# A change to a kernel

A Trainium2 kernel in Tile. Each change is traced through the code before it is run; then its result is given, and at the end why.

## The inputs

From the reference program:

~~~python
D_MODEL = 1024
BATCH = 1
SEQ = 512
DEPTH = 2
SB_HEADS = 4
SB_DIM = 64
DIFF_HEADS = 4
DIFF_QK_DIM = 64
DIFF_V_DIM = 2 * DIFF_QK_DIM
MLA_HEADS = 4
MLA_NOPE = 64
MLA_ROPE = 32
MLA_V = 64
MLA_Q_RANK = 256
MLA_KV_RANK = 128
MIX_WIDTH = SB_HEADS * SB_DIM + DIFF_HEADS * DIFF_V_DIM + MLA_HEADS * MLA_V
W_IN_SPLITS = (
    SB_HEADS * SB_DIM,
    SB_HEADS * SB_DIM,
    SB_HEADS * SB_DIM,
    DIFF_HEADS * 2 * DIFF_QK_DIM,
    DIFF_HEADS * 2 * DIFF_QK_DIM,
    DIFF_HEADS * DIFF_V_DIM,
    MLA_Q_RANK,
    MLA_KV_RANK,
    MLA_ROPE,
)
W_IN_COLS = sum(W_IN_SPLITS)
D_FF = 2816
PLE_DIM = 256
ROPE_THETA = 500000.0
PARTIAL_ROT = DIFF_QK_DIM // 4
Q_BLOCK = 128
EPS = 1e-6
kernel_name = 'hybrid_sb_diff_mla_macaron_trunk'
_drawn_inputs = setup_inputs
def setup_inputs(seed: int = 0) -> dict:
    key = jax.random.key(seed)
    ks = jax.random.split(key, 32)
    f32 = jnp.float32
    def w(k, shape, fan_in):
        return jax.random.normal(k, shape, f32) * (fan_in ** -0.5)
    def gain(k, shape):
        return 1.0 + 0.02 * jax.random.normal(k, shape, f32)
    L, D = DEPTH, D_MODEL
    return {
        'x': jax.random.normal(ks[0], (BATCH, SEQ, D), f32),
        'p': jax.random.normal(ks[1], (DEPTH, BATCH, SEQ, PLE_DIM), f32),
        'positions': jnp.broadcast_to(jnp.arange(SEQ, dtype=jnp.int32), (BATCH, SEQ)),
        'norm_ffn1': gain(ks[2], (L, D)),
        'w_ffn1_gu': w(ks[3], (L, D, 2 * D_FF), D),
        'w_ffn1_down': w(ks[4], (L, D_FF, D), D_FF),
        'norm_mix': gain(ks[5], (L, D)),
        'w_in': w(ks[6], (L, D, W_IN_COLS), D),
        'mla_q_norm': gain(ks[7], (L, MLA_Q_RANK)),
        'mla_w_uq': w(ks[8], (L, MLA_Q_RANK, MLA_HEADS * (MLA_NOPE + MLA_ROPE)), MLA_Q_RANK),
        'mla_kv_norm': gain(ks[9], (L, MLA_KV_RANK)),
        'mla_w_ukv': w(ks[10], (L, MLA_KV_RANK, MLA_HEADS * (MLA_NOPE + MLA_V)), MLA_KV_RANK),
        'diff_lambda_q1': 0.1 * jax.random.normal(ks[11], (L, DIFF_QK_DIM), f32),
        'diff_lambda_k1': 0.1 * jax.random.normal(ks[12], (L, DIFF_QK_DIM), f32),
        'diff_lambda_q2': 0.1 * jax.random.normal(ks[13], (L, DIFF_QK_DIM), f32),
        'diff_lambda_k2': 0.1 * jax.random.normal(ks[14], (L, DIFF_QK_DIM), f32),
        'diff_subln': gain(ks[15], (L, DIFF_V_DIM)),
        'w_out': w(ks[16], (L, MIX_WIDTH, D), MIX_WIDTH),
        'norm_ffn2': gain(ks[17], (L, D)),
        'w_ffn2_gu': w(ks[18], (L, D, 2 * D_FF), D),
        'w_ffn2_down': w(ks[19], (L, D_FF, D), D_FF),
        'norm_ple': gain(ks[20], (L, D)),
        'w_ple_gate': w(ks[21], (L, D, D), D),
        'w_ple_proj': w(ks[22], (L, PLE_DIM, D), PLE_DIM),
        'norm_final': gain(ks[23], (D,)),
    }
def setup_inputs(seed=0):
    import zlib
    import numpy as np
    out = dict(_drawn_inputs(seed))
    spreads = {}
    factors = {'norm_ffn1': 4.646,
     'mla_q_norm': 8.0,
     'mla_kv_norm': 8.0,
     'diff_subln': 15.041,
     'norm_ffn2': 6.753,
     'norm_ple': 64.0,
     'norm_final': 8.46}
    for name, (base, spread) in spreads.items():
        noise = np.random.default_rng([zlib.crc32(name.encode()), seed]).standard_normal(out[name].shape)
        drawn = base * np.exp(spread * noise) if base else spread * noise
        out[name] = __import__('jax').numpy.asarray(drawn.astype(out[name].dtype))
    for name, factor in factors.items():
        out[name] = (out[name] * factor).astype(out[name].dtype)
    return out
~~~

## The kernel

This version passes the check below. Parts that the changes do not touch are left out, as marked.

~~~python
import math
import numpy as np
import concourse.bass as bass
import concourse.bacc as bacc
import concourse.tile as tile
from concourse import mybir
from concourse.bass_utils import run_bass_kernel_spmd
F32 = mybir.dt.float32
F32R = mybir.dt.float32r
I32 = mybir.dt.int32
AF = mybir.ActivationFunctionType
ALU = mybir.AluOpType
AX = mybir.AxisListType
PSUM = bass.MemoryType.PSUM
P = 128
S = 512
D = 1024
KD = D // P
# ... lines 19 to 32 left out
def _chunk_plan():
    plan = []
    def ffn(n):
        for lo, hi in HALVES:
            for j in range(lo, hi):
                plan.append((('g', n, j), KD * P))
                plan.append((('v', n, j), KD * P))
            for m in range(KD):
                plan.append((('dn', n, lo, m, 0), 6 * P))
                plan.append((('dn', n, lo, m, 1), 5 * P))
    ffn(1)
    for c in range(4):
        plan.append((('in', c * P), KD * P))
    for k0, k1 in ((0, 3), (3, 6), (6, 8)):
        plan.append((('sv', k0, k1), (k1 - k0) * 288))
    for k0 in range(0, KD, 2):
        plan.append((('dv', k0, k0 + 2), 2 * 512))
    for h in range(4):
        if h == 2:
            for c in range(3):
# ... lines 53 to 63 stand in the diff
        for m in range(0, KD, step):
            plan.append((('out', k0, k1, m, m + step), 1024))
    ffn(2)
    for m in range(KD):
        plan.append((('pg', m), KD * P))
    return plan
PLAN = _chunk_plan()
WCOLS = sum(c for _, c in PLAN)
def _layer_weights(z, l):
    def kt(w):
        return w.reshape(-1, P, w.shape[1]).transpose(1, 0, 2)
    gu = {1: kt(z['w_ffn1_gu'][l]), 2: kt(z['w_ffn2_gu'][l])}
    dn = {1: kt(z['w_ffn1_down'][l]), 2: kt(z['w_ffn2_down'][l])}
    order = np.concatenate([np.arange(0, 8), np.arange(16, 40), np.arange(8, 16), np.arange(40, 64)])
# ... lines 78 to 81 left out
    uq = z['mla_w_uq'][l].reshape(256, 4, 96)
    rot = uq[:, :, 64:].reshape(256, 2, 2, 2, 16).transpose(0, 1, 3, 2, 4)
    uq = kt(np.concatenate([uq[:, :, :64].reshape(256, 256), rot.reshape(256, 128)], axis=1))
    ukv = z['mla_w_ukv'][l].reshape(P, 4, 128)
    ukv = np.concatenate([ukv[:, :, :64].reshape(P, 256), ukv[:, :, 64:].reshape(P, 256)], axis=1)
    sv = np.concatenate([win[:, :, 512:768], win[:, :, 2688:2720]], axis=2)
    parts = []
    for key, cols in PLAN:
# ... lines 90 to 93 left out
        elif t == 'dn':
            _, n, lo, m, half = key
            k0, k1 = (lo, lo + 6) if half == 0 else (lo + 6, lo + 11)
            w = dn[n][:, k0:k1, m * P:(m + 1) * P]
        elif t == 'in':
            w = win[:, :, key[1]:key[1] + P]
        elif t == 'sv':
            w = sv[:, key[1]:key[2]]
        elif t == 'dv':
            w = win[:, key[1]:key[2], 1792:2304]
        elif t == 'uq':
            w = uq
        elif t == 'ukv':
            w = ukv
        elif t == 'out':
            _, k0, k1, m0, m1 = key
            w = wout[:, k0:k1, m0 * P:m1 * P]
# ... lines 111 to 114 left out
        parts.append(np.ascontiguousarray(w).reshape(-1))
        assert parts[-1].size == P * cols, key
    return np.concatenate(parts)
GAINS = (('norm_ffn1', 8), ('norm_mix', 8), ('norm_ffn2', 8), ('norm_ple', 8),
         ('mla_q_norm', 2), ('mla_kv_norm', 1), ('diff_subln', 1))
# ... lines 120 to 179 left out
    def start(self, engine, outs, ins):
        return max([self.now[engine]] + [self.ready(a, engine) for a in ins]
                   + [self.free.get(self.name(a), 0.0) for a in outs])
    def run(self, engine, cost, outs, ins, after=0.0):
# ... lines 184 to 189 left out
class Meter:
    def __init__(self, eng, clock, name):
        self.eng, self.clock, self.name = eng, clock, name
    def __getattr__(self, method):
        f = getattr(self.eng, method)
        def call(*args, **kw):
            r = f(*args, **kw)
            aps = [(k, v) for k, v in list(enumerate(args)) + list(kw.items()) if hasattr(v, 'tensor')]
# ... lines 198 to 221 left out
class Norm:
# ... lines 223 to 225 left out
    def take(self, k):
        b = self.b
        if self.operands:
            if k % 4 == 0:
                self.xh, self.xl = b.quad(name='xh'), b.quad(name='xl')
            xh, xl = self.xh[:, k % 4], self.xl[:, k % 4]
            b.split(xh, xl, b.res[k], b.gain(self.name, self.l, k))
            self.x.append((xh, xl))
        sq = b.t2(name='sq')
        b.nc.scalar.activation(sq, b.res[k], AF.Square)
        if self.ss is None:
            self.ss = sq
        else:
            b.nc.vector.tensor_tensor(out=self.ss, in0=self.ss, in1=sq, op=ALU.add)
    def rstd(self):
        return self.b.rsqrt(self.b.colsum([self.ss]), D)
SETS = {AF.Silu: 'silu_and_others', AF.Sin: 'silu_and_others', AF.Sigmoid: 'sigmoid_and_others',
# ... lines 243 to 249 stand in the diff
        self.bare = tc.nc
        pool = lambda name, bufs, **kw: ctx.enter_context(tc.tile_pool(name=name, bufs=bufs, **kw))
        self.const = pool('const', 1)
        self.wp = pool('wp', 2)
        self.quads = pool('quads', 10)
        self.temps = pool('temps', 26)
        self.stage = pool('stage', 10)
        self.act_set, self.act_load, self.act_users = None, None, []
        self.small = pool('small', 24)
        self.ps = pool('ps', BANKS['bank'], space=PSUM)
        self.ps2 = pool('ps2', BANKS['bank2'], space=PSUM)
        self.any_bank = 0
        self.slots = {kind: [None] * n for kind, n in BANKS.items()}
        self.held = {kind: set() for kind in BANKS}
        self.chunks = [(l, key, cols) for l in range(depth) for key, cols in PLAN]
        self.offs, o = [], 0
        for l in range(depth):
            o = 0
            for _, cols in PLAN:
                self.offs.append(o)
                o += P * cols
        self.fetched, self.loaded, self.next_fetch, self.next_load, self.next_use = {}, {}, 0, 0, 0
    def t2(self, shape=(P, S), dt=F32, name='t2'):
        return self.temps.tile(list(shape), dt, name=name, tag='t2')
    def quad(self, shape=(P, 4, S), dt=F32R, name='q8'):
        return self.quads.tile(list(shape), dt, name=name, tag='q8')
    def sm(self, w=1, name='sm'):
        return self.small.tile([P, w], F32, name=name, tag='sm')
# ... lines 278 to 289 left out
    def slot(self, kind):
        used = self.nc.clock.used
        return min((used.get(n, 0.0), i) for i, n in enumerate(self.slots[kind]) if n not in self.held[kind])
    def bank(self, name='bank', kind='bank', hold=False):
        ps = (self.ps if kind == 'bank' else self.ps2).tile([P, S], F32, name=name, tag=kind)
        t, i = self.slot(kind)
        self.slots[kind][i] = ps.tensor.name
        self.nc.clock.free[ps.tensor.name] = t + 0.13
        if hold:
            self.held[kind].add(ps.tensor.name)
        return ps
    def bank2(self, name='bank', hold=False):
        return self.bank(name, 'bank2', hold)
    def done(self, ps):
        for held in self.held.values():
            held.discard(ps.tensor.name)
    @staticmethod
    def at_once(steps):
        while True:
# ... lines 309 to 312 left out
    def room(self, kind):
        while len(self.held[kind]) >= BANKS[kind]:
            yield 'blocked'
        yield from self.after(self.slot(kind)[0] + 0.13)
    def when(self, *aps):
        yield from self.after(max(self.nc.clock.ready(a) for a in aps))
# ... lines 319 to 321 left out
    def either(self, name='bank'):
        self.any_bank = (self.any_bank + 1) % 8
        return self.bank(name) if (self.any_bank + 1) * BANKS['bank'] // 8 > self.any_bank * BANKS['bank'] // 8 \
            else self.bank2(name)
# ... lines 326 to 331 left out
    def copy(self, out, in_, scale=None):
        nc = self.nc
        if self.lighter(out, in_) == 'ACT':
            if scale is None:
                nc.scalar.copy(out=out, in_=in_)
            else:
                nc.scalar.activation(out, in_, AF.Copy, scale=scale)
        elif scale is None:
            nc.vector.tensor_copy(out, in_)
        else:
            nc.vector.tensor_scalar(out, in_, scale, None, op0=ALU.mult)
    def st2(self, dt=F32, name='st'):
        return self.stage.tile([P, S], dt, name=name, tag='st')
    def move(self, out, in_):
        self.nc.sync.dma_start(out=out.bitcast(F32), in_=in_.bitcast(F32))
        self.nc.clock.run('DMA', 0.65, [out], [in_], 2.0)
# ... lines 348 to 353 left out
    def weights(self, l, key, ahead=2):
# ... lines 355 to 371 left out
        mm(ps, wh, xh, start=start, stop=False)
        mm(ps, wh, xl, start=False, stop=False)
        mm(ps, wl, xh, start=False, stop=stop)
    def split(self, hi, lo, src, scale=None):
        nc = self.nc
        self.copy(hi, src, scale)
        if scale is None:
            nc.vector.tensor_tensor(out=lo, in0=src, in1=hi.bitcast(F32), op=ALU.subtract)
        else:
            nc.vector.scalar_tensor_tensor(lo, src, scale, hi.bitcast(F32), op0=ALU.mult, op1=ALU.subtract)
    def colsum(self, tiles, bank=None):
        ps = (bank or self.bank)('sum')
        for i, t in enumerate(tiles):
            self.nc.tensor.matmul(ps, self.ones, t, start=i == 0, stop=i == len(tiles) - 1)
        return ps
    def rsqrt_steps(self, ps, n):
        nc = self.nc
        x, y, t = self.t2(name='rx'), self.t2(name='ry'), self.t2(name='rt')
        nc.scalar.activation(x, ps, AF.Identity, scale=1.0 / n, bias=self.eps)
        self.act(y, x, AF.Ln)
        self.act(y, y, AF.Exp, scale=-0.5)
        nc.scalar.activation(t, y, AF.Square)
        yield from self.when(t)
        nc.vector.tensor_tensor(out=t, in0=t, in1=x, op=ALU.mult)
        nc.vector.tensor_scalar(t, t, -0.5, 1.5, op0=ALU.mult, op1=ALU.add)
        nc.vector.tensor_tensor(out=x, in0=y, in1=t, op=ALU.mult)
        return x
    def rsqrt(self, ps, n):
        return self.at_once(self.rsqrt_steps(ps, n))
    def gain(self, name, l, k):
        c = GCOL[name, l] + k
        return self.gains[:, c:c + 1]
# ... lines 404 to 413 left out
        self.ident = cst[:, 8:8 + P]
# ... lines 415 to 441 left out
        self.rope_d, self.rope_m = tabs
# ... lines 443 to 461 left out
    def sincos(self, pos, inv):
# ... lines 463 to 468 left out
        for scale in (2.0 ** 11, 1.0):
# ... lines 470 to 472 left out
            for i, c in enumerate(pc):
                if i < 2:
                    v.scalar_tensor_tensor(r, n, -c, r, op0=ALU.mult, op1=ALU.add)
                elif first:
                    v.tensor_scalar(lo, n, -c, None, op0=ALU.mult)
                    first = False
                else:
                    v.scalar_tensor_tensor(lo, n, -c, lo, op0=ALU.mult, op1=ALU.add)
# ... lines 481 to 483 left out
        s, c = self.t2(name='sin'), self.t2(name='cos')
        self.act(s, r, AF.Sin)
        nc.scalar.activation(t, r, AF.Abs)
        v.tensor_scalar(t, t, -1.0, math.pi / 2.0, op0=ALU.mult, op1=ALU.add)
        self.act(c, t, AF.Sin)
        return s, c
    def ffn(self, l, n, norm, nxt, hook=None):
        nc = self.nc
        x, r = norm.x, None
        for half, (lo, hi) in enumerate(HALVES):
            hid = []
            for q in range(3):
                w = min(4, hi - lo - 4 * q)
                hh, hl = self.quad(name='hh'), self.quad(name='hl')
                hid += [(hh[:, i], hl[:, i]) for i in range(w)]
            for j in range(lo, hi):
                banks = []
                for t in 'gv':
                    wh, wl = self.weights(l, (t, n, j))
                    ps = self.either(t)
                    for k in range(KD):
                        c = slice(k * P, (k + 1) * P)
                        self.mm3(ps, wh[:, c], wl[:, c], x[k][0], x[k][1], k == 0, k == KD - 1)
                    banks.append(ps)
                if r is None:
                    r = norm.rstd()
                g, s, v = self.t2(name='g'), self.t2(name='s'), self.t2(name='v')
                nc.vector.tensor_tensor(out=g, in0=banks[0], in1=r, op=ALU.mult)
                self.act(s, g, AF.Silu)
                nc.vector.tensor_tensor(out=v, in0=banks[1], in1=r, op=ALU.mult)
                nc.vector.tensor_tensor(out=v, in0=v, in1=s, op=ALU.mult)
                self.split(hid[j - lo][0], hid[j - lo][1], v)
                if hook and half == 0 and j == lo + 2:
                    hook()
            for m in range(KD):
                ps = self.either('dn')
                k = 0
                for part in range(2):
                    wh, wl = self.weights(l, ('dn', n, lo, m, part))
                    for i in range(6 - part):
                        c = slice(i * P, (i + 1) * P)
                        self.mm3(ps, wh[:, c], wl[:, c], hid[k][0], hid[k][1], k == 0, k == 10)
                        k += 1
                nc.vector.scalar_tensor_tensor(self.res[m], ps, 0.5, self.res[m], op0=ALU.mult, op1=ALU.add)
                if half == 1:
                    nxt.take(m)
    def proj_t(self, l, key, x, box):
        yield from self.room('bank')
        wh, wl = self.weights(l, key)
        yield from self.when(wh, wl)
        ps = self.bank('pt')
        for k in range(KD):
            c = slice(k * P, (k + 1) * P)
            self.mm3(ps, wh[:, c], wl[:, c], x[k][0], x[k][1], k == 0, k == KD - 1)
            if k % 2:
# ... lines 539 to 547 stand in the diff
                    ts = slice(t * P, (t + 1) * P)
                    xh, xl = x[k][0][:, ts], x[k][1][:, ts]
                    mm = self.nc.tensor.matmul
# ... lines 551 to 581 stand in the diff
        yield from self.when(qs, khh, kll)
        yield from self.room('bank2')
        ps = self.bank2('sc', hold=True)
        q0 = qt * P
        o = ps[:, 0:S - q0]
        self.nc.tensor.matmul(o, qs[:, q0:q0 + P], khh[:, q0:], start=True, stop=False)
        self.nc.tensor.matmul(o, qs[:, q0:q0 + P], kll[:, q0:], start=False, stop=True)
        return o
    def transposed(self, at, qt, a):
        nb = 4 - qt
        yield from self.when(a)
        yield from self.room('bank2')
        ps = self.bank2('tr')
        for b in range(nb):
            self.nc.tensor.transpose(ps[:, b * P:(b + 1) * P], a[:, b * P:(b + 1) * P], self.ident)
        src = ps[:, 0:nb * P].rearrange('p (b q) -> p b q', b=nb)
        sl = (slice(None), slice(qt, 4), slice(qt * P, (qt + 1) * P))
        self.copy(at[sl], src)
    def weighted(self, ps, at, v):
        for kt in (3, 2, 1, 0):
            n = (kt + 1) * P
            self.nc.tensor.matmul(ps[:, 0:n], v(kt), at[:, kt, 0:n], start=kt == 3, stop=kt == 0)
    def rotate_quads(self, ps, tabs, c=None):
        nc = self.nc
        sw = self.t2(name='rs')
        c = self.t2(name='rc') if c is None else c
        for g in range(0, P, 32):
            nc.scalar.copy(out=sw[g:g + 32], in_=ps[g ^ 32:(g ^ 32) + 32])
        nc.vector.tensor_tensor(out=c, in0=ps, in1=tabs[0], op=ALU.mult)
        nc.vector.tensor_tensor(out=sw, in0=sw, in1=tabs[1], op=ALU.mult)
        nc.vector.tensor_tensor(out=c, in0=c, in1=sw, op=ALU.add)
        return c
    def masked(self, ps, n, scale):
        z, nm = self.st2(name='e')[:, 0:n], self.sm(name='nm')
        self.nc.vector.tensor_tensor_reduce(out=z, in0=ps, in1=self.m_incl[:, 0:n], scale=-scale, scalar=3.0e38,
                                            op0=ALU.add, op1=ALU.min, accum_out=nm)
        self.done(ps)
# ... lines 619 to 625 stand in the diff
            t = self.t2(name='lat')
            nc.vector.tensor_tensor(out=t, in0=box[0], in1=st['r'], op=ALU.mult)
            cq.append(t)
# ... lines 629 to 648 stand in the diff
        yield from self.when(*wq, *wk)
        yield from self.room('bank')
        ps = self.bank('kpe')
        for t in range(4):
            nc.tensor.transpose(ps[:, t * P:(t + 1) * P], st['pe'][:, t], self.ident)
        self.rotate_quads(ps, self.rope_m, lq[:, 3])
        yield 'go'
        for m in (2, 0, 1):
            yield from self.room('bank')
            ps = self.bank('uq')
            for k in range(2):
                c = slice(k * 384 + m * P, k * 384 + (m + 1) * P)
                self.mm3(ps, wq[0][:, c], wq[1][:, c], cn[k][0], cn[k][1], k == 0, k == 1)
            if m == 2:
                self.rotate_quads(ps, self.rope_m, lq[:, m])
            else:
                self.copy(lq[:, m], ps)
            yield 'go'
        for m in range(2):
            yield from self.room('bank')
            ps = self.bank('uk')
            c = slice(m * P, (m + 1) * P)
            self.mm3(ps, wk[0][:, c], wk[1][:, c], cn[2][0], cn[2][1], True, True)
            self.copy(lk[:, m], ps)
            yield 'go'
        st['vm'] = self.quad((P, 4, 256), F32, name='vm')
        for t in range(4):
            yield from self.room('bank')
            ps = self.bank('uv')
            ts = slice(t * P, (t + 1) * P)
            mm = nc.tensor.matmul
            mm(ps[:, 0:256], cn[2][0][:, ts], wk[0][:, 256:512], start=True, stop=False)
            mm(ps[:, 0:256], cn[2][0][:, ts], wk[1][:, 256:512], start=False, stop=False)
            mm(ps[:, 0:256], cn[2][1][:, ts], wk[0][:, 256:512], start=False, stop=True)
            self.copy(st['vm'][:, t], ps[:, 0:256])
            yield 'go'
        st['lat'] = lq, lk
    def latent_ops(self, h, lat):
        lq, lk = lat
        pair, odd = h // 2, h % 2
        rows = slice(64 * odd, 64 * odd + 64)
        a, b = (slice(0, 64), slice(64, P))
        q, k = self.t2(name='qlat'), self.t2(name='klat')
        self.move(q[a], lq[rows, pair])
        self.move(q[b], lq[64 * pair:64 * pair + 64, 2])
        self.move(k[a], lk[rows, pair])
        self.move(k[b], lq[rows, 3])
        return q, k
    def diff_qk(self, l, h, x, st):
        out = []
        for c, stack in ((768, self.stack_q), (1280, self.stack_k)):
            box = []
            yield from self.proj_t(l, ('in', c + h * P), x, box)
            out.append(stack(self.rotate_quads(box[0], st['rope'])))
        st['diff', h] = list(zip(*out))
    def out_proj(self, l, k0, k1, mixed, nxt=None):
        step = 8 // (k1 - k0)
        for m0 in range(0, KD, step):
            wh, wl = self.weights(l, ('out', k0, k1, m0, m0 + step))
            for m in range(m0, m0 + step):
                yield from self.room('bank')
                ps = self.bank('wo')
                for k in range(k0, k1):
                    yield from self.when(wh, wl, *mixed[k])
                    o = ((k - k0) * step + m - m0) * P
                    c = slice(o, o + P)
                    self.mm3(ps, wh[:, c], wl[:, c], mixed[k][0], mixed[k][1], k == k0, k == k1 - 1)
                    yield 'go'
                self.nc.vector.tensor_tensor(out=self.res[m], in0=ps, in1=self.res[m], op=ALU.add)
                if nxt:
                    nxt.take(m)
    def ple_proj(self, l, st):
        pin = []
        for k in range(2):
            t = self.t2(name='pin')
            self.nc.gpsimd.dma_start(out=t, in_=self.a['pT'][l, k * P:(k + 1) * P, :])
            ph, pl = self.t2(dt=F32R, name='ph'), self.t2(dt=F32R, name='pl')
            self.split(ph, pl, t)
            pin.append((ph, pl))
        st['ple'] = []
        for m0 in range(0, KD, 4):
            wh, wl = self.weights(l, ('pp', m0, m0 + 4))
            for m in range(4):
                yield from self.room('bank')
                yield from self.when(wh, wl, *pin[0], *pin[1])
                ps = self.bank('pp')
                for k in range(2):
                    c = slice((k * 4 + m) * P, (k * 4 + m + 1) * P)
                    self.mm3(ps, wh[:, c], wl[:, c], pin[k][0], pin[k][1], k == 0, k == 1)
                t = self.t2(name='ppj')
                self.copy(t, ps)
                st['ple'].append(t)
                yield 'go'
    def sb_stage(self, st, h, qt):
        nc = self.nc
        n = S - qt * P
        z = yield from self.scores(st['sb'][h], qt)
        nc.vector.tensor_tensor(out=z[:, 0:P], in0=z[:, 0:P], in1=self.m_strict, op=ALU.add)
        run, beta = self.st2(name='run')[:, 0:n], self.st2(name='beta')[:, 0:n]
        self.act(run, z, AF.Sigmoid, scale=-0.125)
        self.act(beta, z, AF.Sigmoid, scale=0.125)
        self.done(z)
        yield from self.when(run)
        nc.vector.tensor_tensor_scan(run, run, run, 1.0, ALU.mult, ALU.min)
        yield from self.when(beta)
        nc.vector.tensor_tensor(out=beta[:, 1:n], in0=beta[:, 1:n], in1=run[:, 0:n - 1], op=ALU.mult)
        st['weights', 'sb', h, qt] = beta
    def diff_stage(self, st, l, h, qt):
        nc = self.nc
        n = S - qt * P
        z = []
        for c in range(2):
            ps = yield from self.scores(st['diff', h][c], qt)
            z.append(self.masked(ps, n, 0.125))
        sm, r = self.sm(2, name='sum'), self.sm(2, name='rec')
        for c, (e, nm) in enumerate(z):
            yield from self.when(e, nm)
            self.act(e, e, AF.Exp, scale=-1.0, bias=nm, accum_out=sm[:, c:c + 1])
        (e0, _), (e1, _) = z
        yield from self.when(sm)
        nc.vector.reciprocal(r, sm)
        nc.vector.tensor_tensor(out=r[:, 1:2], in0=r[:, 1:2], in1=self.lam[:, l:l + 1], op=ALU.mult)
        yield from self.when(r)
        self.copy(e1, e1, r[:, 1:2])
        yield from self.when(e1)
        nc.vector.scalar_tensor_tensor(e0, e0, r[:, 0:1], e1, op0=ALU.mult, op1=ALU.subtract)
        st['weights', 'df', h, qt] = e0
    def mla_stage(self, st, h, qt):
        nc = self.nc
        q0 = qt * P
        n = S - q0
        q, k = st['ops', h]
        yield from self.when(q, k)
        yield from self.room('bank2')
        ps = self.bank2('msc', hold=True)[:, 0:n]
        nc.tensor.matmul(ps, q[:, q0:q0 + P], k[:, q0:], start=True, stop=True)
        e, nm = self.masked(ps, n, 96.0 ** -0.5)
        yield from self.when(e, nm)
        sm, r = self.sm(name='sum'), self.sm(name='rec')
        self.act(e, e, AF.Exp, scale=-1.0, bias=nm, accum_out=sm)
        yield from self.when(sm)
        nc.vector.reciprocal(r, sm)
        yield from self.when(r)
# ... lines 792 to 798 stand in the diff
        ps = st['av']
        rows = slice(64 * (h % 2), 64 * (h % 2) + 64)
        self.weighted(ps[rows], at, lambda kt: st[v][:, kt, 64 * h:64 * h + 64])
        if h % 2 == 1:
            mh, ml = self.t2(dt=F32R, name='mh'), self.t2(dt=F32R, name='ml')
            self.split(mh, ml, ps)
# ... lines 805 to 811 stand in the diff
        o, sq = self.t2(name='do'), self.t2(name='dsq')
        self.copy(o, ps)
        yield from self.when(o)
        self.nc.scalar.activation(sq, o, AF.Square)
        st['do'].append((o, sq))
    def diff_norm(self, st, l):
        nc = self.nc
        while len(st['do']) < 4:
            yield 'blocked'
        yield from self.when(*(sq for _, sq in st['do']))
        yield from self.room('bank2')
        ps = self.bank2('dss')
        for h in range(4):
            nc.tensor.matmul(ps, self.select[:, 96 - 32 * h:96 - 32 * h + P], st['do'][h][1], start=h == 0, stop=h == 3)
        rr = yield from self.rsqrt_steps(ps, P)
        yield from self.when(rr)
        for h in range(4):
            o = st['do'][h][0]
            yield from self.room('bank2')
            ps = self.bank2('drr')
            nc.tensor.matmul(ps, self.spread[:, h], rr, start=True, stop=True)
            nc.vector.tensor_tensor(out=o, in0=o, in1=ps, op=ALU.mult)
            mh, ml = self.t2(dt=F32R, name='mh'), self.t2(dt=F32R, name='ml')
            self.split(mh, ml, o, self.sub_gain[:, l:l + 1])
            st['mixed'][2 + h] = (mh, ml)
            yield 'go'
    def until(self, gen, mark):
        for y in gen:
# ... lines 840 to 847 stand in the diff
            for t in threads:
                if wait.get(t, 0.0) > now['PE']:
                    continue
                y = next(t, 'end')
                if y == 'end':
                    threads.remove(t)
                    break
                if y == 'blocked':
                    continue
                if y == 'go':
                    break
                wait[t] = y
                if y <= now['PE']:
                    break
            else:
                times = [wait[t] for t in threads if wait.get(t, 0.0) > now['PE']]
                assert times, 'no thread can go on'
                now['PE'] = min(times)
# ... lines 866 to 918 stand in the diff
                        yield 'blocked'
                    stage = self.diff_stage(st, l, h, qt)
                else:
                    while 'lat' not in st:
                        yield 'blocked'
                    for i in range(min(h + 2, 4) if qt == 3 else 0):
                        if ('ops', i) not in st:
                            st['ops', i] = self.latent_ops(i, st['lat'])
                    stage = self.mla_stage(st, h, qt)
                under_way.append((kind, h, qt))
                self.spawn(stage, scores)
                yield 'go'
        def values():
            for kind, h, qt in stages:
                while ('weights', kind, h, qt) not in st:
                    yield 'blocked'
                if qt == 3:
                    at = self.quad(dt=F32, name='at')
                yield from self.transposed(at, qt, st.pop(('weights', kind, h, qt)))
                under_way.pop(0)
                yield 'go'
                if qt == 0:
                    if kind == 'df':
                        finish = self.diff_finish(st, h, at)
                    else:
                        finish = self.join_heads(st, h, at, 'vs' if kind == 'sb' else 'vm', 0 if kind == 'sb' else 6)
# ... lines 945 to 962 stand in the diff
            yield from self.ple_proj(l, st)
            while any(k not in st['mixed'] for k in (6, 7)):
# ... lines 965 to 970 stand in the diff
        nc = self.nc
        x, r = norm.x, None
        for m in range(KD):
            wh, wl = self.weights(l, ('pg', m))
            ps = self.either('pg')
            for k in range(KD):
                c = slice(k * P, (k + 1) * P)
                self.mm3(ps, wh[:, c], wl[:, c], x[k][0], x[k][1], k == 0, k == KD - 1)
            if r is None:
                r = norm.rstd()
            t = self.t2(name='gate')
            nc.vector.tensor_tensor(out=t, in0=ps, in1=r, op=ALU.mult)
            self.act(t, t, AF.Sigmoid)
            nc.vector.tensor_tensor(out=t, in0=t, in1=proj[m], op=ALU.mult)
            nc.vector.tensor_tensor(out=self.res[m], in0=t, in1=self.res[m], op=ALU.add)
            nxt.take(m)
    def final(self, norm):
        nc = self.nc
        r = norm.rstd()
        for k in range(KD):
            t = self.t2(name='fin')
            nc.vector.scalar_tensor_tensor(t, self.res[k], self.gain('norm_final', 0, k), r, op0=ALU.mult,
                                           op1=ALU.mult)
            nc.sync.dma_start(out=self.out[k * P:(k + 1) * P, :], in_=t)
    def run(self):
        norm = lambda name, l, **kw: Norm(self, name, l, **kw)
        self.setup()
        n1 = norm('norm_ffn1', 0)
        for k in range(KD):
            n1.take(k)
        for l in range(self.depth):
            nm, n2, npl = (norm(n, l) for n in ('norm_mix', 'norm_ffn2', 'norm_ple'))
# ... lines 1003 to 1005 left out
            n1 = norm('norm_ffn1', l + 1) if l + 1 < self.depth else norm('norm_final', 0, operands=False)
# ... lines 1007 to 1012 left out
def kernel(**inputs):
# ... lines 1014 to 1016 left out
    aps = {k: nc.dram_tensor(f'in_{k}', v.shape, mybir.dt.from_np(v.dtype), kind='ExternalInput').ap()
           for k, v in arrays.items()}
    out = nc.dram_tensor('out', (D, S), F32, kind='ExternalOutput').ap()
# ... lines 1020 to 1023 left out
~~~

## The check

Each version is built for the chip and then run in the instruction-level simulator with its race detector on. The run must end, and the outputs must be finite and agree with the reference within bounds. A version can fail by a data race, a semaphore race, a deadlock, NaN or inf, wrong values, a read of memory that it has not written, or a refusal by the build. The simulator fills memory that was never written with NaN and refuses most reads of bytes that still belong to an earlier tile. Tile gives a tile its slot at its first write; tiles of one tag take their slots in the order in which the code first writes them, while other ready work may be reordered; a deadlock over slots is found when the kernel is built. The race detector takes semaphore waits and drains, with what follows from them, as order. Queue order serves between TensorE's matmuls and transposes, except in the row-tile case below; on another engine it does not order a compute instruction's write after an earlier compute instruction's read, whatever the distance. It also counts as data races, when nothing orders them, two engines on one PSUM bank and 32-partition quadrant, reads included; two matmuls from different row tiles of one tiling mode into one bank and quadrant; and two Pool instructions in which different Q7 cores both read or both write the same 16 partitions, the cores being counted from each operand's start partition. A wait on an engine's compute instruction covers its earlier compute instructions. Most reads of SBUF or PSUM bytes last written under another tensor's name are refused, padding included.

## Change 1, to the kernel above

~~~diff
--- before.py
+++ after.py
@@ -53,11 +53,10 @@
                 plan.append((('in', 2304 + c * P), KD * P))
         plan.append((('in', 768 + h * P), KD * P))
         plan.append((('in', 1280 + h * P), KD * P))
+    plan.append((('uq',), 2 * 384))
+    plan.append((('ukv',), 512))
     for k0, k1 in ((0, 2), (2, 6), (6, 8)):
         step = 8 // (k1 - k0)
-        if k0 == 2:
-            plan.append((('uq',), 2 * 384))
-            plan.append((('ukv',), 512))
         if k0 == 6:
             for m in range(0, KD, 4):
                 plan.append((('pp', m, m + 4), 2 * 4 * P))
@@ -243,7 +242,7 @@
         AF.Exp: 'natural_log_exp_and_others', AF.Ln: 'natural_log_exp_and_others'}
 BIAS = 0.5
 WINDOW = 4
-BANKS = {'bank': 3, 'bank2': 5}
+BANKS = {'bank': 4, 'bank2': 4}
 class Body:
     def __init__(self, tc, ctx, a, out, depth=DEPTH):
         self.tc, self.nc, self.a, self.out, self.depth = tc, Engines(tc.nc), a, out, depth
@@ -539,9 +538,13 @@
                 yield 'go'
         box.append(ps)
     def proj_n(self, l, keys, x, n):
-        banks = [self.either('pn') for _ in range(4)]
+        while self.held['bank']:
+            yield 'blocked'
+        yield from self.room('bank')
+        banks = [self.bank('pn', hold=True) for _ in range(4)]
         for key in keys:
             wh, wl = self.weights(l, key)
+            yield from self.when(wh, wl)
             for k in range(key[1], key[2]):
                 c = slice((k - key[1]) * n, (k - key[1] + 1) * n)
                 for t in range(4):
@@ -551,31 +554,33 @@
                     mm(banks[t][:, 0:n], xh, wh[:, c], start=k == 0, stop=False)
                     mm(banks[t][:, 0:n], xh, wl[:, c], start=False, stop=False)
                     mm(banks[t][:, 0:n], xl, wh[:, c], start=False, stop=k == KD - 1)
+                    if t % 2:
+                        yield 'go'
         return banks
     def stack_q(self, q):
         qh, ql = self.t2(dt=F32R, name='qh'), self.t2(dt=F32R, name='ql')
         self.split(qh, ql, q)
-        out = []
-        for h in range(2):
-            rows = slice(64 * h, 64 * h + 64)
-            qs = self.t2(dt=F32R, name='qs')
-            self.move(qs[0:64], qh[rows])
-            self.move(qs[64:128], ql[rows])
-            out.append(qs)
+        out = [self.t2(dt=F32R, name='qs') for _ in range(2)]
+        def move():
+            yield from self.when(qh, ql)
+            for h in range(2):
+                rows = slice(64 * h, 64 * h + 64)
+                self.move(out[h][0:64], qh[rows])
+                self.move(out[h][64:128], ql[rows])
+        self.spawn(move())
         return out
     def stack_k(self, k):
         parts = self.t2(dt=F32R, name='kh'), self.t2(dt=F32R, name='kl')
         self.split(parts[0], parts[1], k)
-        out = []
-        for h in range(2):
-            rows = slice(64 * h, 64 * h + 64)
-            dup = []
-            for p in parts:
-                t = self.t2(dt=F32R, name='kdup')
-                self.move(t[0:64], p[rows])
-                self.move(t[64:128], p[rows])
-                dup.append(t)
-            out.append(dup)
+        out = [[self.t2(dt=F32R, name='kdup') for _ in parts] for _ in range(2)]
+        def move():
+            yield from self.when(*parts)
+            for h in range(2):
+                rows = slice(64 * h, 64 * h + 64)
+                for t, p in zip(out[h], parts):
+                    self.move(t[0:64], p[rows])
+                    self.move(t[64:128], p[rows])
+        self.spawn(move())
         return out
     def scores(self, st, qt):
         qs, (khh, kll) = st
@@ -619,7 +624,7 @@
         return z, nm
     def latents(self, l, x, st):
         nc = self.nc
-        cq, cn, sums = [], [], []
+        cq, sums = [], []
         for c in range(3):
             box = []
             yield from self.proj_t(l, ('in', 2304 + c * P), x, box)
@@ -629,20 +634,28 @@
             sq = self.t2(name='sq')
             nc.scalar.activation(sq, t, AF.Square)
             sums.append(sq)
-        yield 'projected'
-        yield from self.when(*sums)
-        yield from self.room('bank')
-        rq = yield from self.rsqrt_steps(self.colsum(sums[0:2]), 256)
-        yield from self.room('bank')
-        rk = yield from self.rsqrt_steps(self.colsum(sums[2:3]), 128)
-        for c in range(3):
-            t = cq[c]
-            nc.vector.tensor_tensor(out=t, in0=t, in1=(rq, rk)[c // 2], op=ALU.mult)
-            ch, cl = self.t2(dt=F32R, name='ch'), self.t2(dt=F32R, name='cl')
-            g = self.gain('mla_q_norm', l, c) if c < 2 else self.gain('mla_kv_norm', l, 0)
-            self.split(ch, cl, t, g)
-            cn.append((ch, cl))
-        yield 'summed'
+        def norms():
+            yield from self.when(*sums)
+            yield from self.room('bank')
+            rq = yield from self.rsqrt_steps(self.colsum(sums[0:2]), 256)
+            yield from self.room('bank')
+            rk = yield from self.rsqrt_steps(self.colsum(sums[2:3]), 128)
+            cn = []
+            for c in range(3):
+                t = cq[c]
+                nc.vector.tensor_tensor(out=t, in0=t, in1=(rq, rk)[c // 2], op=ALU.mult)
+                ch, cl = self.t2(dt=F32R, name='ch'), self.t2(dt=F32R, name='cl')
+                g = self.gain('mla_q_norm', l, c) if c < 2 else self.gain('mla_kv_norm', l, 0)
+                self.split(ch, cl, t, g)
+                cn.append((ch, cl))
+                yield 'go'
+            st['cn'] = cn
+        self.spawn(norms(), st['scores'])
+    def latent_heads(self, l, st):
+        nc = self.nc
+        while 'cn' not in st:
+            yield 'blocked'
+        cn = st['cn']
         yield from self.when(*(t for c in cn for t in c))
         wq, wk = self.weights(l, ('uq',)), self.weights(l, ('ukv',))
         lq, lk = self.quad(dt=F32, name='latq'), self.quad((P, 2, S), F32, name='latk')
@@ -792,7 +805,9 @@
         self.copy(e, e, r)
         st['weights', 'ml', h, qt] = e
     def join_heads(self, st, h, at, v, tile0):
-        yield from self.when(at)
+        while v not in st:
+            yield 'blocked'
+        yield from self.when(at, st[v])
         if h % 2 == 0:
             yield from self.room('bank2')
             st['av'] = self.bank2('av', hold=True)
@@ -805,7 +820,9 @@
             self.done(ps)
             st['mixed'][tile0 + h // 2] = (mh, ml)
     def diff_finish(self, st, h, at):
-        yield from self.when(at)
+        while 'dv' not in st:
+            yield 'blocked'
+        yield from self.when(at, st['dv'])
         yield from self.room('bank2')
         ps = self.bank2('dav')
         self.weighted(ps, at, lambda kt: st['dv'][:, kt, h * P:(h + 1) * P])
@@ -840,8 +857,8 @@
             if y == mark:
                 return
             yield y
-    def spawn(self, thread, before):
-        self.threads.insert(self.threads.index(before), thread)
+    def spawn(self, thread, before=None):
+        self.threads.insert(self.threads.index(before) if before else 0, thread)
     def weave(self, threads):
         self.threads, now, wait = threads, self.nc.clock.now, {}
         while threads:
@@ -866,53 +883,59 @@
     def mixing(self, l, norm, nxt):
         nc = self.nc
         st = {'mixed': {}, 'do': []}
-        x, r = norm.x, None
-        qs, ks = [], []
-        for c in range(4):
-            box = []
-            for _ in self.proj_t(l, ('in', c * P), x, box):
-                pass
-            if r is None:
-                r = st['r'] = norm.rstd()
-            t = self.t2(name='sbqk')
-            nc.vector.tensor_tensor(out=t, in0=box[0], in1=r, op=ALU.mult)
-            if c < 2:
-                qs += self.stack_q(t)
-            else:
-                ks += self.stack_k(t)
-        st['sb'] = list(zip(qs, ks))
-        st['rope'] = []
-        for tab in self.rope_d:
-            t = self.t2(name='rot')
-            nc.vector.tensor_tensor(out=t, in0=tab, in1=r, op=ALU.mult)
-            st['rope'].append(t)
-        ps = self.bank('rt')
-        for t in range(4):
-            nc.tensor.transpose(ps[:, t * P:(t + 1) * P], r[:, t * P:(t + 1) * P], self.ident)
-        rt = self.sm(4, name='rt')
-        nc.vector.tensor_copy(rt, ps.rearrange('p (t c) -> p t c', t=4)[:, :, 0])
-        vs = st['vs'] = self.quad((P, 4, 256), F32, name='vs')
-        pe = st['pe'] = self.temps.tile([P, 4, P], F32, name='pe', tag='t2')
-        nc.gpsimd.memset(pe, 0.0)
-        banks = self.proj_n(l, [('sv', 0, 3), ('sv', 3, 6), ('sv', 6, 8)], x, 288)
-        for t in range(4):
-            nc.scalar.activation(vs[:, t], banks[t][:, 0:256], AF.Copy, scale=rt[:, t:t + 1])
-            src = banks[t][:, 256:288].rearrange('p (x i) -> p x i', x=2)
-            for odd in range(2):
-                half = pe[:, t, 64 * odd:64 * odd + 64].rearrange('p (x o i) -> p x o i', x=2, o=2)
-                nc.scalar.activation(half[:, :, odd], src, AF.Copy, scale=rt[:, t:t + 1])
-        dv = st['dv'] = self.quad(dt=F32, name='dv')
-        banks = self.proj_n(l, [('dv', k, k + 2) for k in range(0, KD, 2)], x, 512)
-        for t in range(4):
-            nc.scalar.activation(dv[:, t], banks[t], AF.Copy, scale=rt[:, t:t + 1])
-        kinds = ('sb', 'df', 'ml')
-        stages = [(kind, h, qt) for kind in kinds for h in range(4) for qt in (3, 2, 1, 0)]
+        x = norm.x
+        def start():
+            r, qs, ks = None, [], []
+            for c in range(4):
+                box = []
+                yield from self.proj_t(l, ('in', c * P), x, box)
+                if r is None:
+                    r = st['r'] = norm.rstd()
+                t = self.t2(name='sbqk')
+                nc.vector.tensor_tensor(out=t, in0=box[0], in1=r, op=ALU.mult)
+                if c < 2:
+                    qs += self.stack_q(t)
+                else:
+                    ks += self.stack_k(t)
+            st['sb'] = list(zip(qs, ks))
+            st['rope'] = []
+            for tab in self.rope_d:
+                t = self.t2(name='rot')
+                nc.vector.tensor_tensor(out=t, in0=tab, in1=r, op=ALU.mult)
+                st['rope'].append(t)
+            yield from self.room('bank')
+            ps = self.bank('rt')
+            for t in range(4):
+                nc.tensor.transpose(ps[:, t * P:(t + 1) * P], r[:, t * P:(t + 1) * P], self.ident)
+            rt = self.sm(4, name='rt')
+            nc.vector.tensor_copy(rt, ps.rearrange('p (t c) -> p t c', t=4)[:, :, 0])
+            vs = self.quad((P, 4, 256), F32, name='vs')
+            pe = st['pe'] = self.temps.tile([P, 4, P], F32, name='pe', tag='t2')
+            nc.gpsimd.memset(pe, 0.0)
+            banks = yield from self.proj_n(l, [('sv', 0, 3), ('sv', 3, 6), ('sv', 6, 8)], x, 288)
+            for t in range(4):
+                self.copy(vs[:, t], banks[t][:, 0:256], rt[:, t:t + 1])
+                src = banks[t][:, 256:288].rearrange('p (x i) -> p x i', x=2)
+                for odd in range(2):
+                    half = pe[:, t, 64 * odd:64 * odd + 64].rearrange('p (x o i) -> p x o i', x=2, o=2)
+                    self.copy(half[:, :, odd], src, rt[:, t:t + 1])
+                self.done(banks[t])
+            st['vs'] = vs
+            dv = self.quad(dt=F32, name='dv')
+            banks = yield from self.proj_n(l, [('dv', k, k + 2) for k in range(0, KD, 2)], x, 512)
+            for t in range(4):
+                self.copy(dv[:, t], banks[t], rt[:, t:t + 1])
+                self.done(banks[t])
+            st['dv'] = dv
+        stages = [(kind, h, qt) for kind in ('sb', 'df', 'ml') for h in range(4) for qt in (3, 2, 1, 0)]
         under_way = []
         def scores():
             for kind, h, qt in stages:
                 while len(under_way) >= WINDOW:
                     yield 'blocked'
                 if kind == 'sb':
+                    while 'sb' not in st:
+                        yield 'blocked'
                     stage = self.sb_stage(st, h, qt)
                 elif kind == 'df':
                     while ('diff', h) not in st:
@@ -945,18 +968,16 @@
                     self.spawn(finish, values)
                     yield 'go'
         def fill():
-            lat = self.latents(l, x, st)
+            yield from start()
             yield from self.diff_qk(l, 0, x, st)
             yield from self.diff_qk(l, 1, x, st)
-            yield from self.until(lat, 'projected')
+            yield from self.latents(l, x, st)
             yield from self.diff_qk(l, 2, x, st)
-            while ('weights', 'sb', 3, 0) not in st and 1 not in st['mixed']:
+            while 1 not in st['mixed']:
                 yield 'blocked'
-            yield from self.until(lat, 'summed')
             yield from self.diff_qk(l, 3, x, st)
+            yield from self.latent_heads(l, st)
             for k0, k1 in ((0, 2), (2, 6)):
-                if k0 == 2:
-                    yield from lat
                 while any(k not in st['mixed'] for k in range(k0, k1)):
                     yield 'blocked'
                 yield from self.out_proj(l, k0, k1, st['mixed'])
@@ -965,6 +986,7 @@
                 yield 'blocked'
             yield from self.out_proj(l, 6, 8, st['mixed'], nxt)
         values, scores = values(), scores()
+        st['scores'] = scores
         self.weave([values, self.diff_norm(st, l), scores, fill()])
         return st['ple']
     def ple(self, l, proj, norm, nxt):
~~~

### Trace

1. The hunks, in order.
- Plan: `uq`, `ukv` move ahead of `('out', 0, 2, ...)`. This touches the chunk order and the `wp` pool.
- `BANKS`: `ps` goes from 3 to 4 banks, `ps2` from 5 to 4.
- `proj_n`: becomes a generator, takes four held `bank` tiles, and yields at odd t.
- `stack_q`, `stack_k`: `qs` and `kdup` (tag `t2`) are allocated at once, and their DMAs are written by a spawned thread.
- `latents`: the norms become a spawned thread that sets `st['cn']`; the rest becomes `latent_heads`.
- `join_heads`, `diff_finish`: block until `vs`, `vm` or `dv` is in `st`.
- `spawn`: without `before`, inserts at index 0.
- `mixing`: the prologue becomes `start()` inside `fill`. Scaled copies go through `self.copy`, and the sb scores begin once `'sb'` is set.
- `fill`: new order, with `latent_heads` before `out_proj(0, 2)`; `st['scores']` is added.

2. Does the weight order match the plan? `fill` consumes in 0..3, sv ×3, dv ×4, diff 0, diff 1, in 2304+, diff 2, diff 3, then uq, ukv in `latent_heads`, then out(0,2), out(2,6), pp, out(6,8). The new plan lists the same sequence. Only `fill` calls `weights` during the weave, since `norms()` and `move()` use none. `wq` and `wk` are live together as before. The order agrees.

3. PSUM space is 4 + 4 = 8 tiles of [128, 512] fp32, 2 KiB each, which fills the eight banks. For `either`, with 4: any_bank=1 gives 8//8=1 > 4//8=0, so `bank`; any_bank=2 gives 12//8=1 > 1 false, so `bank2`; any_bank=0 gives 0 > 0 false, so `bank2`. The kinds alternate, and all are [P, S].

4. Can tag `bank` starve while `proj_n` holds all four? During the sv and dv projections the other threads that take banks are sb stages, `transposed`, `join_heads` and `diff_norm`, which all take `bank2`. `rt` is read by `tensor_copy(rt, ...)`, written before `proj_n`. The sv banks are read by the copies and marked `done` before the dv call, so `held['bank']` is empty there. `norms()` uses `bank`, but it is spawned later by `latents`. No cycle forms on this tag.

5. Tag `bank2` with four slots. `room` blocks while `len(held) >= 4`. A score bank is held from `scores` until `done(z)` in `sb_stage` or `done(ps)` in `masked`, with no yield between. In `diff_stage` component 0 is released before component 1 asks. `av` is the only long hold, so `tr` always finds room. `dss` is read by the first activation of `rsqrt_steps` before its first yield. Four slots suffice.

6. Do readers come after the deferred moves in the trace? Tile derives its waits from the order in which instructions are traced, so a read traced before its write has nothing to wait on. For c=0, `stack_q` returns two `qs` tiles and inserts `move()` at index 0. `fill` goes on to `proj_t` for c=1 and yields at `room` or 'go'. On the next pass `move` is first, yields the ready time of `qh, ql`, and sleeps until `now['PE']` passes it. Each projection issues 24 fp32r matmuls, so the moves for c=0..2 get their turn during later projections.

7. For c=3, `ks += self.stack_k(t)` spawns its move and `st['sb'] = list(zip(qs, ks))` follows with no yield. The next yield is `room('bank')` before `rt`. On that pass the new `move` sleeps on `when(*parts)`, because the chain matmul, `tensor_tensor`, copy, subtract ends after `now['PE']`. `scores` then spawns sb stages (0,3), (0,2), (0,1), (0,0) and stops at `WINDOW = 4`. Head 0 uses `qs[0]` from c=0 and `ks[0]` from c=2. Heads 2 and 3 use the c=3 tiles and lie eight stages later, by which time their move has run. The c=2 move was spawned one full projection earlier, so its trace probably precedes the first score matmul, though only by modelled time.

8. The same question for `diff_qk`. The k stack is spawned last, and `st['diff', h] = list(zip(*out))` follows at once. Its `move` first waits for `rotate_quads` (four ScalarE copies, three VectorE operations) and `split`, several microseconds past `now['PE']`. If `scores` stands in `while ('diff', h) not in st` with the window open, it spawns `diff_stage` on the next pass. The only guard is then `yield from self.when(qs, khh, kll)`, which asks `clock.ready` about tiles that have no writer yet. The bodies of `ready` and `after` are left out. No printed line blocks until the move has been traced: there is no flag in `st` set by `move()`, as there is for `cn`, `vs` and `dv`.

9. Does `scores` reach head h before its move? The sb stages now start before sv and dv. Those two projections are 96 matmuls at N=288 and 96 at N=512, followed by 48 each for diff 0 and diff 1. `values` does not stop at `join_heads`, which is spawned, so 16 sb stages drain during this work. Then `fill` runs diff 1, three latent projections, diff 2, and waits on `mixed[1]`. The three latent projections put 72 more matmuls between `('diff', 1)` and `('diff', 2)`, and 120 in all up to that point. The scores thread, favoured over `fill` in the thread list, needs only four stages per head. It plausibly catches up at head 0, 2 or 3. The matmul `matmul(o, qs[...], khh[:, q0:])` would then be traced before any write of `khh`, a read of an unwritten tile. Whether it catches up depends on the clock model, so this is possible and not certain.

10. Slot pressure on `t2`, 26 slots. In `start()`, the live tiles are `rx` (as r), 4 `qs`, 8 `kdup`, 2 `rot` and `pe`, about 16, plus `sbqk` and the hi/lo pair in transit. That equals the old peak, and the sb tiles are now freed earlier. Each diff head adds 6 stacked tiles, with 5 in transit. Around diff 3 the live set holds 2 `rot`, `pe`, 6 `cn`, 4 `mh/ml` for mixed 0 and 1, up to 6 `do/dsq`, and 6 to 12 stacked tiles. That gives about 25 to 31 if all overlap. In the old order the same tiles were live at diff 3, after 'summed'. Now `latent_heads` runs before `out_proj(0, 2)`, so `cn` and `pe` free first and `mixed[0..1]` later. The freeing readers of `cn` need `rs`. First writes follow trace order, so a cycle needs more than 26 live in trace order, and the count cannot be fixed without the clock.

11. Slot pressure on `q8`, 10 slots. Live are 4 x quads, `vs`, `dv`, `at`, then `latq`, `latk`, `vm`. The x quads end with diff 3, before `latent_heads`. While `join_heads` blocks on `'vs'`, each finished sb head keeps its `at`. During sv at most 4 `at` + 4 x + `vs` = 9, and `dv` makes 10. This fits exactly. `diff_finish` cannot pile up, since diff heads follow dv.

12. New operands. `self.copy` with an fp32 [P, 1] scale from PSUM runs on ScalarE or VectorE, and both may read PSUM. Two engines may now read one `banks[t]`; these are accesses to one Tile tensor, which the bank tracking serialises. `pe` is zeroed by the memset before the copies. `st['scores']` is set before the weave, and `scores` is still in the list when `norms()` is spawned. `join_heads` on `vm` is flagged before its copies are traced, but ml stages wait for `'lat'`, which is set after them.

13. Weighing. The weight order, PSUM space and bank holds close. The open access is the score matmul on `kdup` or `qs`, guarded only by `when` on unwritten tiles (steps 8 and 9). If it is hit, it appears as a read of memory that the tile never wrote. Second comes a `t2` slot deadlock at build (step 10), which is possible but not shown. The forecast is the unwritten read, with a pass next if the clock keeps `scores` behind the moves.

Verdict before the run: it reads memory that it has not written, or goes out of bounds (chance of passing: 38 in 100).

### Result

The version read memory that it had not written, or went out of bounds.

~~~text
RuntimeError: Attempt to read data for sbuf tensor kdup_3453 (id: 504) accessed memory that's potentially conflicting with
  - kh_2807 (line 272, 
~~~

## Trying a fix

Steps 8 and 9 found it: `kdup_3453` (id 504) is read before its deferred write, while its bytes still belong to `kh_2807`, allocated by `t2` at line 272; the message is cut there. Readers need a traced-move flag. `join_heads` may likewise overtake the write of `st['av']`.

~~~diff
--- before.py
+++ after.py
@@ -261,4 +261,5 @@
         self.slots = {kind: [None] * n for kind, n in BANKS.items()}
         self.held = {kind: set() for kind in BANKS}
+        self.unmoved = set()
         self.chunks = [(l, key, cols) for l in range(depth) for key, cols in PLAN]
         self.offs, o = [], 0
@@ -562,4 +563,5 @@
         self.split(qh, ql, q)
         out = [self.t2(dt=F32R, name='qs') for _ in range(2)]
+        self.unmoved.update(t.tensor.name for t in out)
         def move():
             yield from self.when(qh, ql)
@@ -568,4 +570,5 @@
                 self.move(out[h][0:64], qh[rows])
                 self.move(out[h][64:128], ql[rows])
+            self.unmoved.difference_update(t.tensor.name for t in out)
         self.spawn(move())
         return out
@@ -574,4 +577,5 @@
         self.split(parts[0], parts[1], k)
         out = [[self.t2(dt=F32R, name='kdup') for _ in parts] for _ in range(2)]
+        self.unmoved.update(t.tensor.name for dup in out for t in dup)
         def move():
             yield from self.when(*parts)
@@ -581,8 +585,11 @@
                     self.move(t[0:64], p[rows])
                     self.move(t[64:128], p[rows])
+            self.unmoved.difference_update(t.tensor.name for dup in out for t in dup)
         self.spawn(move())
         return out
     def scores(self, st, qt):
         qs, (khh, kll) = st
+        while any(t.tensor.name in self.unmoved for t in (qs, khh, kll)):
+            yield 'blocked'
         yield from self.when(qs, khh, kll)
         yield from self.room('bank2')
@@ -806,5 +813,5 @@
         st['weights', 'ml', h, qt] = e
     def join_heads(self, st, h, at, v, tile0):
-        while v not in st:
+        while v not in st or st.get(('joined', v), 0) != h:
             yield 'blocked'
         yield from self.when(at, st[v])
@@ -815,4 +822,5 @@
         rows = slice(64 * (h % 2), 64 * (h % 2) + 64)
         self.weighted(ps[rows], at, lambda kt: st[v][:, kt, 64 * h:64 * h + 64])
+        st['joined', v] = h + 1
         if h % 2 == 1:
             mh, ml = self.t2(dt=F32R, name='mh'), self.t2(dt=F32R, name='ml')
~~~

Each score matmul is now traced after the moves that write its operands, so Tile can order the read, and heads join in sequence on `av`. The moves themselves wait only for modelled time, so no thread cycle appears. The later scores shift `t2` first writes over 26 slots and could expose a slot deadlock, and the early fault may have hidden another. A pass is more likely than not. Chance of passing: 72 in 100.

The patched version passed the check.

The pass confirms that score matmuls traced behind the moves no longer read unwritten bytes, and that this order brings no slot deadlock; the patched version was not run on a chip. The patch cures the fault and keeps the deferred moves. The `('joined', v)` guard rests on a guess at the left-out `after`, and no run tested it alone. A place to mend is `st['do'].append((o, sq))`, which follows yields although `diff_norm` takes position as head.

## Why change 1 failed

The rule that decides the case is the simulator's refusal of bytes that still belong to an earlier tile, given under the check: a reader traced before its tile's first write has no write to wait for. The message does not name the reader; the only printed lines that read a `kdup` tile are the two matmuls in `scores`, and the patched version, which holds these back until the moves are traced, passed. Before the change the moves were traced inline in `stack_k`, ahead of any reader.

A chip would be harmed too (not run): nothing orders the matmul after the DMA, so it multiplies leftover bytes.

The trace in hindsight. Step 8 decided it: "No printed line blocks until the move has been traced". The result shows that a `kdup` read did overtake its move. It does not name the head, sb or diff. The failing version was built, so step 10's `t2` deadlock did not occur, nor did it in the patched version.

Steps 6, 7, 8 and 9 rested on the left-out `ready` and `after` or on guessed timing. Step 11 saw finished heads wait on `'vs'`, but no step asked in which order they then take `st['av']`.

To carry over. When a change moves the writes of a tile into a deferred thread of a kernel's own trace scheduler, check that no reader can use the tile until those writes have been traced. A wait on an estimated ready time does not give that order for a tile that has no writer yet.
